# A change to a kernel

A Trainium2 kernel in Tile. Each change is traced through the code before it is run; then its result is given, and at the end why.

## The inputs

From the reference program:

~~~python
D_MODEL = 1024
BATCH = 1
SEQ = 256
DEPTH = 2
N_META = 16
HEAD_DIM = 64
N_Q_HEADS = 8
N_KV_HEADS = 2
GROUP = N_Q_HEADS // N_KV_HEADS
ATTN_WIDTH = N_Q_HEADS * HEAD_DIM
KV_WIDTH = N_KV_HEADS * HEAD_DIM
WINDOW = 128
BLOCK = 128
CONV_CH = D_MODEL // 2
CONV_WIDTH = 31
N_BUCKETS = 32
MAX_DISTANCE = 128
D_FF = 2816
N_EXPERTS = 8
TOP_K = 2
D_EXPERT = 1408
N_DENSE = (DEPTH + 1) // 2
N_MOE = DEPTH // 2
ALPHA = (2 * DEPTH) ** 0.25
BETA = (8 * DEPTH) ** -0.25
LN_EPS = 1e-5
Q_END = ATTN_WIDTH
K_END = Q_END + KV_WIDTH
V_END = K_END + KV_WIDTH
GLU_END = V_END + 2 * CONV_CH
GA_END = GLU_END + D_MODEL
GC_END = GA_END + D_MODEL
IN_WIDTH = GC_END
GRID_W = 64
CTX_LEN = 256
N_MIXERS = 2
N_HEADS = 16
HEAD_DIM_2 = D_MODEL // N_HEADS
NA_KH = 8
NA_KW = 16
NA_QCB = NA_KW
NA_KCB = 2 * NA_KW
WA_KV_HEADS = 4
WA_GROUPS = N_HEADS // WA_KV_HEADS
WA_WINDOW = 128
WA_BLOCK = 128
FFN_RES = 0.5
ROPE_BASE = 10000.0
N_MOD = 9
ALPHA_2 = (2 * DEPTH) ** 0.25
NEG_INF = -1e30
def setup_inputs(seed=0):
    out = dict(first_inputs(seed))
    for name, value in second_inputs(seed + 1).items():
        if name != "x":
            out[name + "_2"] = value
    return out
def setup_inputs(seed=0):
    import zlib
    import numpy as np
    out = dict(_drawn_inputs(seed))
    spreads = {}
    factors = {'conv_b': 4.659,
     'conv_ln_g': 14.112,
     'conv_ln_b': 26.286,
     'sinks': 23.664,
     'ctx_2': 121.39,
     'b_mod_2': 7.934,
     'na_rpb_2': 64.0,
     'wa_sinks_2': 143.894,
     'rel_bias': 2.817,
     'c_ctx_2': 3.21}
    for name, (base, spread) in spreads.items():
        noise = np.random.default_rng([zlib.crc32(name.encode()), seed]).standard_normal(out[name].shape)
        drawn = base * np.exp(spread * noise) if base else spread * noise
        out[name] = __import__('jax').numpy.asarray(drawn.astype(out[name].dtype))
    for name, factor in factors.items():
        out[name] = (out[name] * factor).astype(out[name].dtype)
    return out
~~~

## The kernel

This version passes the check below. Parts that the changes do not touch are left out, as marked.

~~~python
import functools
import itertools
import math
from contextlib import ExitStack, contextmanager, nullcontext
import numpy as np
import concourse.bass as bass
import concourse.tile as tile
from concourse import mybir
from concourse._compat import with_exitstack
from concourse.masks import make_identity
F32 = mybir.dt.float32
F32R = mybir.dt.float32r
# ... lines 13 to 15 left out
OP = mybir.AluOpType
PSUM = bass.MemoryType.PSUM
AX = mybir.AxisListType.X
P = 128
D = 1024
KD = D // P
SEQ = 256
N_META = 16
L = N_META + SEQ
CTX = 256
W2 = SEQ + CTX
LAT, CT = N_META, L
WID = 2 * L
NH1, NKV1 = 8, 2
NH2, NKV2 = 16, 4
HD = 64
WINDOW = 128
CONV_CH = 512
KC = CONV_CH // P
CONV_W = 31
PAD = CONV_W - 1
N_BUCKETS = 32
D_FF = 2816
NE = 8
D_EXP = 1408
GRID_W = 64
# ... lines 42 to 47 stand in the diff
       ("ln_g_2", 6 * D), ("ln_b_2", 6 * D)]
ALPHA = 4 ** 0.25
EPS = 1e-5
FFN_RES = 0.5
NEG = -1e30
NMOD = 9
WB = L + P
TOK1 = [(0, 16), (16, 128), (144, 128)]
# ... lines 56 to 58 left out
def shape_constants():
    c = {}
    d = np.arange(L)
# ... lines 62 to 65 left out
    onehot[bucket, L - 1 - d] = 1.0
# ... lines 67 to 80 left out
    col = np.where((j >= ws) & (j < ws + NA_KW), 0.0, -NEG).astype(np.float32)
    c["mask2"] = np.tile(col, (1, 6))
# ... lines 83 to 89 left out
    n = HD // 4
# ... lines 91 to 93 left out
    for i in range(P):
        dd = i % HD
        pos = (t // GRID_W if dd < HD // 2 else t % GRID_W).astype(np.float32)
        ang = (pos * inv[dd % n]).astype(np.float32)
        cs[i, :SEQ], cs[i, SEQ:] = np.cos(ang), np.sin(ang)
        if dd % (HD // 2) < n:
            rot[i + n, i] = -1.0
        else:
            rot[i - n, i] = 1.0
    c["rope"] = cs
    c["rot"] = rot
    tri = np.ones((P, 2 * P), np.float32)
# ... lines 106 to 111 stand in the diff
    def __init__(self, ctx, tc, a):
        self.tc, self.nc, self.a = tc, tc.nc, a
        self.cp = ctx.enter_context(tc.tile_pool(name="const", bufs=1))
        self.raws = ctx.enter_context(tc.tile_pool(name="raws", bufs=1))
        self.wp = ctx.enter_context(tc.tile_pool(name="weights", bufs=1))
        self.ps = ctx.enter_context(tc.tile_pool(name="psum", bufs=2, space=PSUM))
        self.px = None
# ... lines 119 to 125 stand in the diff
    @contextmanager
    def weights(self, parts):
        with ExitStack() as es:
            if parts > 2:
                wx = es.enter_context(self.pool("wx"))
                self.turns = itertools.cycle([(self.wp, 2), (wx, parts - 2)] + [(self.wp, 2)] * (parts == 3))
            else:
                self.turns = itertools.cycle([(self.wp, 2)])
            yield
    def unit(self, src, kc, ncol):
        nc = self.nc
        raw = self.raws.tile([P, kc, ncol], F32, name="raw", tag="raw", bufs=4)
        nc.sync.dma_start(out=raw, in_=src)
        wp, bufs = next(self.turns)
        w = wp.tile([P, 2, kc, ncol], F32R, name="wt", tag="wt", bufs=bufs)
        nc.scalar.activation(w[:, 0], raw, AF.Copy)
        nc.vector.tensor_sub(w[:, 1], raw, w[:, 0])
        return w[:, 0], w[:, 1]
    def wslice(self, w, k0, kc, c0, n):
        return w[k0 * P:(k0 + kc) * P, c0:c0 + n].rearrange("(k p) n -> p k n", p=P)
    def mm_ps(self):
        return self.pm.tile([P, 512], F32, name="mm", tag="mm", bufs=self.nmm)
    def tr_ps(self):
        return self.ps.tile([P, 512], F32, name="tr", tag="tr", bufs=2)
    def x_ps(self, tag, bufs=1):
        return self.px.tile([P, 512], F32, name=tag, tag=tag, bufs=bufs)
    def back_ps(self):
        return self.x_ps(*next(self.backs)) if self.backs else self.tr_ps()
    def s_ps(self):
        return self.x_ps("sc", self.nsc)
    def pv_ps(self):
        return self.x_ps("pv", self.npv)
    def wm_ps(self):
        return self.x_ps("wm")
    @contextmanager
    def main_banks(self, n):
        self.nmm = n
        with self.pool(f"mm{n}", space=PSUM) as self.pm:
            yield
    @contextmanager
    def banks(self, name):
        with self.pool(name, space=PSUM) as self.px:
            yield
    def mm3(self, out, hi, lo, uh, ul, first, last):
        nc = self.nc
        nc.tensor.matmul(out, hi, uh, start=first, stop=False)
        nc.tensor.matmul(out, hi, ul, start=False, stop=False)
        nc.tensor.matmul(out, lo, uh, start=False, stop=last)
    def prod(self, w, m, u, c0, n, kc, ku=0):
        pt = self.mm_ps()
        hi, lo = w
        for k in range(kc):
# ... lines 178 to 190 stand in the diff
        if scale == 1.0:
            nc.vector.tensor_sub(lo, src, hi)
        else:
            nc.vector.scalar_tensor_tensor(lo, src, scale, hi, op0=OP.mult, op1=OP.subtract)
    def stats(self, src, n, f):
        st = self.ln.tile([P, 2, 6], F32, name="st", tag="st", bufs=4)
        for i in range(f // 512):
            self.nc.vector.bn_stats(out=st[:n, i], in_=src(i))
        return st
    def moments(self, st, n, f):
        nc = self.nc
        mv = self.ln.tile([P, 3], F32, name="mv", tag="mv", bufs=4)
        nc.vector.bn_aggr(out=mv[:n, 0:2], in_=st[:n, :f // 512].rearrange("p a b -> p (a b)"))
        nc.vector.tensor_scalar(mv[:n, 1:2], mv[:n, 1:2], EPS, None, op0=OP.add)
        nc.gpsimd.tensor_tensor(mv[:n, 2:3], mv[:n, 1:2], self.mhalf[:n], op=OP.pow)
        return mv
    def center(self, xt, mv, n, f):
        nc = self.nc
        nc.vector.tensor_scalar(xt[:n, :f], xt[:n, :f], mv[:n, 0:1], mv[:n, 2:3],
                                op0=OP.subtract, op1=OP.mult)
    def to_tokens(self, r, cols, n, kc):
        nc = self.nc
        xt = self.ln.tile([P, kc * P], F32, name="xt", tag="xt", bufs=self.xtb)
        pts = []
        for h in range(kc // 4):
            pt = self.tr_ps()
            for k in range(4):
                nc.tensor.transpose(pt[:n, k * P:(k + 1) * P], r[:, 4 * h + k, cols:cols + n], self.ident)
            nc.scalar.activation(xt[:n, h * 512:(h + 1) * 512], pt[:n], AF.Copy)
            pts.append(pt)
        st = self.stats(lambda i: pts[i][:n], n, kc * P)
        self.center(xt, self.moments(st, n, kc * P), n, kc * P)
        return xt
    def to_features(self, xs, toks, kc, evac, later=None):
        b0 = toks[0][0]
        tot = toks[-1][0] + toks[-1][1] - b0
# ... lines 227 to 239 left out
    def norm(self, r, c0, toks, evac, kc=KD):
        xs = []
        for t0, n in toks:
            xs.append(self.to_tokens(r, c0 + t0, n, kc))
        self.to_features(xs, toks, kc, *(evac if isinstance(evac, tuple) else (evac,)))
        return xs
# ... lines 246 to 248 left out
        def evac(k, pt):
            t = self.ln.tile([P, 272], F32, name="ut", tag="ut", bufs=2)[:, :n]
            nc.scalar.activation(t, pt, AF.Identity, scale=g[:, k:k + 1], bias=b[:, k:k + 1])
            nc.vector.tensor_copy(u[0][:, k, sl], t)
            nc.vector.tensor_sub(u[1][:, k, sl], t, u[0][:, k, sl])
# ... lines 254 to 259 left out
    def consts(self):
        self.ident = self.cp.tile([P, P], F32, name="ident")
# ... lines 262 to 264 left out
    def params(self):
# ... lines 266 to 273 left out
        self.sk1 = cp.tile([P, 2, NH1], F32, name="sk1")
# ... lines 275 to 279 left out
    def scaled_params(self, pool):
        nc, a = self.nc, self.a
        hc = self.cp.tile([P, 2, 2, KC], F32, name="hc")
        self.half = hc
        for i in range(2):
            for j, nm in enumerate(("conv_ln_g", "conv_ln_b")):
                nc.vector.tensor_scalar(hc[:, i, j], self.col(nm, 4 * i, 4), 0.5, None, op0=OP.mult)
        self.dw = pool.tile([P, 2, KC, CONV_W], F32, name="dw")
        dw = self.dw.rearrange("p i k j -> p (i k j)")
        nc.sync.dma_start(out=dw, in_=a["taps"])
        nc.vector.tensor_scalar(dw, dw, 0.5, None, op0=OP.mult)
    def col(self, name, i=0, n=KD, scaled=False):
        c = self.at[name] + i
        return (self.colsA if scaled else self.cols)[:, c:c + n]
    def silu_c(self):
# ... lines 295 to 297 left out
        for t, nm in enumerate(("c_2", "c_ctx_2")):
            th = cp.tile([P, KD], F32, name=f"ct{t}")
            nc.scalar.activation(th, self.col(nm), AF.Tanh, scale=0.5)
            nc.vector.scalar_tensor_tensor(th, th, 1.0, self.col(nm), op0=OP.add, op1=OP.mult)
            nc.vector.tensor_scalar(s[:, :, t], th, 0.5, None, op0=OP.mult)
# ... lines 303 to 307 left out
            nc.vector.memset(self.unit2[:, t, t:t + 1], 1.0)
        self.md = tc.dram_tile([2, 2, NMOD * D], F32, name="md")
    def modulation(self, pool, i, q0, q1):
        nc, a, md, s = self.nc, self.a, self.md, self.csilu
        QW = 1536
# ... lines 313 to 319 stand in the diff
                                     start=k == 0, stop=k == KD - 1, tile_position=(0, 32 * j))
                if k < KD - 1:
                    yield
            ev = pool.tile([P, 384], F32, name="wme", tag="wme", bufs=2)
            nc.scalar.activation(ev, pt[:, :384], AF.Copy)
            for t in range(2):
                nc.gpsimd.dma_start(out=md[i, t, qd * QW:(qd + 1) * QW].rearrange("(j n) -> j n", j=4), in_=ev[t:P:32])
            yield
    def modulation_by_rows(self, i, q0, q1):
        nc, a, md = self.nc, self.a, self.md
        QW = 512
        for qd in range(q0, q1):
            acc = self.ln.tile([P, D], F32, name="macc", tag="xt", bufs=self.xtb).rearrange("p (t n) -> p t n", t=2)
            for k0 in range(0, KD, 4):
                raw = self.raws.tile([P, 4, QW], F32, name="raw", tag="raw", bufs=4)
                nc.sync.dma_start(out=raw, in_=self.wslice(a["w_mod_2"][i], 4 * (k0 // 4), 4, qd * QW, QW))
                for k in range(4):
                    for t in range(2):
                        c = self.csilu[:, k0 + k, t:t + 1]
                        if k0 + k == 0:
                            nc.vector.tensor_scalar(acc[:, t], raw[:, k], c, None, op0=OP.mult)
                        else:
                            nc.vector.scalar_tensor_tensor(acc[:, t], raw[:, k], c, acc[:, t], op0=OP.mult, op1=OP.add)
                if k0 == 0:
                    yield
            pt = self.tr_ps()
            for t in range(2):
                for j in range(4):
                    nc.tensor.matmul(pt[32 * j:32 * j + 32, :P], self.unit2[:, t], acc[:, t, j * P:(j + 1) * P],
                                     start=t == 0, stop=t == 1, tile_position=(0, 32 * j))
            ev = self.ln.tile([P, 272], F32, name="mev", tag="ut", bufs=2)[:, :P]
            nc.scalar.activation(ev, pt[:, :P], AF.Copy)
            for t in range(2):
                nc.gpsimd.dma_start(out=md[i, t, qd * QW:(qd + 1) * QW].rearrange("(j n) -> j n", j=4), in_=ev[t:P:32])
# ... lines 354 to 361 left out
        pt = self.tr_ps()
# ... lines 363 to 368 left out
    def fill(self, n=1):
        for _ in range(n):
            if self.mods is not None and next(self.mods, self) is self:
                self.mods = None
    def mcol(self, i, t, j):
        return self.mod[:, i, t, j * KD:(j + 1) * KD]
    def modulated(self, i, t, js, g, b, nm):
        nc = self.nc
        G = self.cp.tile([P, KD], F32, name=f"G{nm}")
        B = self.cp.tile([P, KD], F32, name=f"B{nm}")
# ... lines 379 to 383 left out
        nc.vector.scalar_tensor_tensor(B, sc, 1.0, b, op0=OP.add, op1=OP.mult)
# ... lines 385 to 389 left out
        for nm, src, shape in (("oh", "onehot", [N_BUCKETS, WB]), ("rb", "rel_bias", [N_BUCKETS, NH1]),
                               ("mask1", "mask1", [P, 432])):
# ... lines 392 to 394 left out
    def bias1_rows(self, bp):
        nc = self.nc
        oh, rb, _ = self.bias_in
        pt = self.tr_ps()
# ... lines 399 to 401 left out
    def bias1(self, B):
# ... lines 403 to 406 left out
        yield
        tiles = ((0, 16, L - 1, 16), (16, 144, L - 1 - 16, P), (160, 272, L - 1 - 144, P))
        for b0, n, x0, rows in tiles:
            nc.gpsimd.dma_start(out=B[:rows, :, b0:b0 + n],
                                in_=bass.AP(tensor=fd.tensor, offset=fd.offset + x0,
                                            ap=[[WB - 1, rows], [P * WB, NH1], [1, n]]))
        for b0, n, x0, rows in tiles:
            m = mask[:rows, b0:b0 + n].unsqueeze(1).to_broadcast([rows, NH1, n])
            nc.gpsimd.tensor_add(B[:rows, :, b0:b0 + n], B[:rows, :, b0:b0 + n], m)
        yield
    def embed(self):
# ... lines 418 to 420 left out
        for i, (t0, n) in enumerate(TOK1):
            xt = self.ln.tile([P, D], F32, name="xt", tag="xt", bufs=self.xtb)
            nc.sync.dma_start(out=xt[:n], in_=a["meta_tokens"] if i == 0 else x[:, i - 1])
            xs.append(xt)
            if i == 0:
                self.params()
        todo = []
        for (t0, n), xt in zip(TOK1, xs):
            mv = self.moments(self.stats(lambda i: xt[:n, i * 512:(i + 1) * 512], n, D), n, D)
            todo.append((xt, mv, n, D))
            if len(todo) > 1:
                self.center(*todo.pop(0))
        nc.vector.tensor_scalar(self.colsA, self.cols, ALPHA, None, op0=OP.mult)
# ... lines 434 to 547 stand in the diff
            nc.scalar.activation(th, pt, AF.Tanh, scale=self.half[:, i, 0, k:k + 1], bias=self.half[:, i, 1, k:k + 1])
            nc.vector.tensor_scalar(y, pt, self.col("conv_ln_g", 4 * i + k, 1), self.col("conv_ln_b", 4 * i + k, 1),
# ... lines 550 to 571 stand in the diff
            hid = []
            for c in range(0, fn, 2):
                m2 = min(2, fn - c)
                ua = self.unit(self.wslice(wa, 0, KD, ca + (f0 + c) * P, m2 * P), KD, m2 * P)
                uv = self.unit(self.wslice(wv, 0, KD, cv + (f0 + c) * P, m2 * P), KD, m2 * P)
                for m in range(m2):
                    pa = self.prod(ua, m, u, c0, n, KD)
                    pv = self.prod(uv, m, u, c0, n, KD)
                    t = pool.tile([P, n], F32, name="sl", tag="sl", bufs=2)
                    nc.scalar.activation(t, pa, AF.Silu)
                    if scale_by is not None:
                        nc.vector.tensor_mul(t, t, scale_by)
                    nc.vector.tensor_mul(t, t, pv)
                    hh = pool.tile([P, 1, n], F32R, name="hh", tag="hh", bufs=hbufs)
# ... lines 586 to 592 stand in the diff
                    pt = self.mm_ps()
                    for k in range(fn):
# ... lines 595 to 601 stand in the diff
            self.nc.vector.tensor_add(r, r, pt)
        return f
    def route(self, pool, rp, h32):
        nc, a = self.nc, self.a
        rt = rp.tile([P, KD, NE], F32, name="rt")
# ... lines 607 to 622 left out
        pt = self.mm_ps()
# ... lines 624 to 627 left out
        pt = self.mm_ps()
        for t in range(2):
            nc.tensor.transpose(pt[:, t * NE:(t + 1) * NE], lt[:, t * P:(t + 1) * P], self.ident[:NE, :NE])
# ... lines 631 to 639 left out
        pt = self.tr_ps()
# ... lines 641 to 698 left out
        args = (pool, pos, wgt, xh, xl)
# ... lines 700 to 703 left out
        cur, late = self.dispatch(*args, runs[0]), None
# ... lines 705 to 735 left out
        c0 = CT if todo[0][0] in (0, 4) else LAT
# ... lines 737 to 763 left out
        u, _, ws = cur
# ... lines 765 to 811 left out
    def ffn2(self, i, j, hA, n, after, cols=None, order=(0, 1)):
# ... lines 813 to 820 left out
        def evac(m, pt, g):
            for t, (c0, cn) in enumerate(gs):
                if g[0] <= c0 < g[0] + g[1]:
                    r = hA[:, m, c0:c0 + cn]
                    nc.vector.scalar_tensor_tensor(r, pt[:, c0 - g[0]:c0 - g[0] + cn], gates[t][:, m:m + 1], r,
                                                   op0=OP.mult, op1=OP.add)
# ... lines 827 to 844 left out
                hid = [[pool.tile([P, n], F32R, name=nm, tag=nm, bufs=8) for nm in ("hh", "hl")] for _ in range(fn)]
# ... lines 846 to 870 left out
    def ln2(self, i, j, hA, nxt):
        g, b = self.col("ln_g_2", (3 * i + j) * KD), self.col("ln_b_2", (3 * i + j) * KD)
        ga, ba = (self.col(nm, (3 * i + j) * KD, scaled=True) for nm in ("ln_g_2", "ln_b_2"))
        def f(t):
            G, B = self.modulated(nxt[0], t, nxt[1], g, b, f"{i}{j}{t}")
# ... lines 876 to 878 left out
    def stack_q(self, dst, src, scale=1.0):
# ... lines 880 to 890 left out
        q, kh, kl, bias, init = it["q"], it["kh"], it["kl"], it["bias"], it["init"]
        nk = kh.shape[-1]
        sp = self.s_ps()
        nc.tensor.matmul(sp[:, :nk], q, kh, start=True, stop=False)
        nc.tensor.matmul(sp[:, :nk], q, kl, start=False, stop=True)
        st = pool.tile([P, 4], F32, name="st4", tag="st4", bufs=6)
        m, rs, es, m1 = (st[:, j:j + 1] for j in range(4))
# ... lines 898 to 916 left out
        nch = it["kh"].shape[-1] // P
        tp = self.tr_ps()
        for c in range(nch):
            nc.tensor.transpose(tp[:, c * P:(c + 1) * P], Pt[:, c * P:(c + 1) * P], self.ident)
        src = tp[:, :nch * P].rearrange("p (c q) -> p c q", c=nch)
# ... lines 922 to 928 left out
        nch = it["kh"].shape[-1] // P
# ... lines 930 to 942 left out
                    PT = pool.tile([P, 4, SEQ], F32, name="PT", tag="PT", bufs=2)
# ... lines 944 to 955 left out
        def evac(m, pt, g):
            for t, (c0, cn) in enumerate(halves(n)):
                if g[0] <= c0 < g[0] + g[1]:
                    r = hA[:, m, c0:c0 + cn]
                    nc.vector.scalar_tensor_tensor(r, pt[:, c0 - g[0]:c0 - g[0] + cn], self.mcol(i, t, 5)[:, m:m + 1], r,
                                                   op0=OP.mult, op1=OP.add)
# ... lines 962 to 972 left out
        src = a["na_rpb_2"][0]
# ... lines 974 to 985 left out
        def fill(j, rest):
            if j < len(gens):
                n = -(-left[j] // rest)
                left[j] -= n
                for _ in itertools.islice(gens[j], n):
                    pass
# ... lines 992 to 994 left out
        for src, kc, ncol in srcs:
# ... lines 996 to 1000 left out
        pt = self.mm_ps()[:, :n]
# ... lines 1002 to 1009 left out
        pt = self.mm_ps()[:, :256]
# ... lines 1011 to 1039 left out
                        def q_evac(pt):
                            with self.ahead(HURRY if cn < W2 and c0 == 0 else 0):
                                for s in range(2):
                                    self.stack_q(hs[2 * m + s][0][:, c0:c0 + cn], pt[s * HD:(s + 1) * HD], -HD ** -0.5)
# ... lines 1044 to 1205 left out
    def final(self, hA, out):
# ... lines 1207 to 1213 left out
        todo = []
        for t0, n in TOK2:
# ... lines 1216 to 1222 left out
        for t0, pts, mv in todo:
            xt = self.ln.tile([P, D], F32, name="xt", tag="xt", bufs=self.xtb)
# ... lines 1225 to 1229 left out
    def run(self, out):
        a = self.a
        self.consts()
        with ExitStack() as es:
            hA = self.block1(es)
# ... lines 1235 to 1237 left out
            with self.ffn_phase(4):
                g, b, ga, ba = self.ln_cols("ln2", 1)
                G, B = self.modulated(0, 0, 0, g, b, "in0")
                self.norm(h2, 0, TOK2, self.affine_out(G, B, ga, ba, self.U, h2, 0, SEQ))
# ... lines 1242 to 1259 left out
    def ffn_phase(self, parts):
        with self.weights(parts), self.main_banks(3), self.banks("pf"), self.pool("ln2", side="right") as self.ln:
            self.lag, self.backs = 4, itertools.repeat(("tb", 3))
            yield
            self.lag, self.backs = 0, None
    def block1(self, es):
        nc, a = self.nc, self.a
        self.act = es.enter_context(self.pool("act", side="right"))
        hA = self.act.tile([P, KD, WID], F32, name="hA")
        u = self.V = [self.act.tile([P, KD, WID], F32R, name=f"u{s}") for s in range(2)]
        with ExitStack() as e1:
            e1.enter_context(self.main_banks(2))
            with ExitStack() as e2:
                e2.enter_context(self.banks("px1"))
                self.backs, self.lag = itertools.cycle([("sc", 2), ("sc", 2), ("pv", 1)]), 1
# ... lines 1275 to 1307 stand in the diff
                h32 = hA[:, :, CT:CT + SEQ]
                def h_evac(k, pt):
                    nc.vector.tensor_scalar(h32[:, k], pt, g[:, k:k + 1], b[:, k:k + 1],
                                            op0=OP.mult, op1=OP.add)
                    nc.scalar.activation(hA[:, k, LAT:CT], pt, AF.Identity, scale=ga[:, k:k + 1],
                                         bias=ba[:, k:k + 1])
                self.xtb = 2
                with self.pool("ln", side="right") as self.ln:
                    xs = self.norm(hA, LAT, TOK2, h_evac)
                    self.backs, self.lag = None, 0
                    self.moe(pool, xs, h32, hA)
        return hA
    def enter_ctx(self, hA):
# ... lines 1321 to 1323 left out
        for t in range(2):
            xt = self.ln.tile([P, D], F32, name="xc", tag="xt", bufs=self.xtb)
            nc.sync.dma_start(out=xt, in_=ctxp[:, t])
            xs.append(xt)
        G, B = self.modulated(0, 1, 0, None, None, "in1")
        ev = self.affine_out(G, B, None, None, self.V, None, CT, CTX)
        def later(k, pt):
            nc.scalar.activation(hA[:, k, CT:CT + CTX], pt, AF.Copy, scale=ALPHA)
        self.to_features(xs, TOK2, KD, ev, later)
    def ln_cols(self, nm, i):
        return [self.col(f"{nm}_{x}", i * KD, scaled=sc) for sc in (False, True) for x in ("g", "b")]
# ... lines 1335 to 1337 left out
_INS = ["x", "meta_tokens", "rel_bias", "w_in",
        "sinks", "w_attn_proj", "w_conv_proj", "w_out", "ln1_g", "ln1_b", "ffn_w_gate", "ffn_w_up", "ffn_w_down",
# ... lines 1340 to 1342 left out
def kernel(**inputs):
# ... lines 1344 to 1346 left out
    arrays, args = {}, {}
    for name in _INS:
        arr = np.ascontiguousarray(inputs[name])
        arrays[f"in_{name}_dram"] = arr
        args[name] = nc.dram_tensor(f"in_{name}_dram", arr.shape, mybir.dt.from_np(arr.dtype),
# ... lines 1352 to 1354 left out
    for name, arr in laid.items():
        arrays[f"in_{name}_dram"] = arr = np.ascontiguousarray(arr)
        args[name] = nc.dram_tensor(f"in_{name}_dram", arr.shape, mybir.dt.from_np(arr.dtype),
                                    kind="ExternalInput").ap()
    for name, arr in shape_constants().items():
        arrays[f"const_{name}_dram"] = arr
        args[name] = nc.dram_tensor(f"const_{name}_dram", arr.shape, mybir.dt.from_np(arr.dtype),
# ... lines 1362 to 1367 left out
~~~

## The check

Each version is built for the chip and then run in the instruction-level simulator with its race detector on. The run must end, and the outputs must be finite and agree with the reference within bounds. A version can fail by a data race, a semaphore race, a deadlock, NaN or inf, wrong values, a read of memory that it has not written, or a refusal by the build. The simulator fills memory that was never written with NaN and refuses most reads of bytes that still belong to an earlier tile. Tile gives a tile its slot at its first write; tiles of one tag take their slots in the order in which the code first writes them, while other ready work may be reordered; a deadlock over slots is found when the kernel is built.

## Change 1, to the kernel above

~~~diff
--- before.py
+++ after.py
@@ -42,6 +42,9 @@
 NA_KH, NA_KW = 8, 16
 NA_ROWS = 7
 HURRY = 600
+ATT1 = [(0, 16, 16, 0), (16, 128, 144, 16), (144, 128, 272, 160)]
+PACE = (1.7, 2.2)
+MIX = {mybir.EngineType.PE, mybir.EngineType.DVE, mybir.EngineType.Activation}
 FIRST = {mybir.EngineType.PE, mybir.EngineType.DVE, mybir.EngineType.Activation, mybir.EngineType.Pool}
 PAR = [("emb_ln_g", D), ("emb_ln_b", D), ("ln1_g", 2 * D), ("ln1_b", 2 * D), ("ln2_g", 2 * D), ("ln2_b", 2 * D),
        ("conv_b", 2 * CONV_CH), ("conv_ln_g", 2 * CONV_CH), ("conv_ln_b", 2 * CONV_CH), ("c_2", D), ("c_ctx_2", D),
@@ -106,6 +109,18 @@
     tri[:, :P] = np.arange(P)[:, None] < np.arange(P)[None, :]
     c["tri"] = tri
     return c
+class Feed:
+    def __init__(self, load, srcs):
+        self.unit, self.srcs, self.ready = load, iter(srcs), []
+    def load(self):
+        src = next(self.srcs, None)
+        if src:
+            self.ready.append(self.unit(*src))
+        return src
+    def get(self):
+        if not self.ready:
+            self.load()
+        return self.ready.pop(0)
 def halves(n):
     return [(0, SEQ), (SEQ, CTX)] if n == W2 else [(0, n)]
 class Net:
@@ -119,7 +134,6 @@
     xtb = 3
     lag = 0
     backs = None
-    nwm = 3
     nsc, npv = 2, 1
     def pool(self, name, **kw):
         return self.tc.tile_pool(name=name, bufs=1, reuse_waits="tile", **kw)
@@ -178,13 +192,6 @@
             self.mm3(pt[:, :n], hi[:, k, m * P:(m + 1) * P], lo[:, k, m * P:(m + 1) * P],
                      u[0][:, ku + k, c0:c0 + n], u[1][:, ku + k, c0:c0 + n], k == 0, k == kc - 1)
         return pt[:, :n]
-    def linear(self, w, col0, ncols, u, c0, n, evac, kc=KD, step=256):
-        for c in range(0, ncols, step):
-            nn = min(step, ncols - c)
-            wt = self.unit(self.wslice(w, 0, kc, col0 + c, nn), kc, nn)
-            for m in range(nn // P):
-                evac(c // P + m, self.prod(wt, m, u, c0, n, kc))
-            self.fill()
     def split(self, src, hi, lo, scale=1.0):
         nc = self.nc
         nc.scalar.activation(hi, src, AF.Copy, scale=scale)
@@ -313,7 +320,7 @@
         for qd in range(q0, q1):
             pt = self.wm_ps()
             for k in range(KD):
-                raw = pool.tile([P, QW], F32, name="wm", tag="wm", bufs=self.nwm)
+                raw = self.raws.tile([P, QW], F32, name="wm", tag="raw", bufs=4)
                 nc.sync.dma_start(out=raw, in_=a["w_mod_2"][i, k * P:(k + 1) * P, qd * QW:(qd + 1) * QW])
                 for j in range(4):
                     nc.tensor.matmul(pt[32 * j:32 * j + 32, :384], s[:, k, :], raw[:, j * 384:(j + 1) * 384],
@@ -434,114 +441,200 @@
         self.center(*todo.pop(0))
         return xs
     def attention1(self, i, pool, q, kT, vtok, B, o):
-        nc = self.nc
-        tiles = [(0, 16, 16, 0), (16, 128, 144, 16), (144, 128, 272, 160)]
-        for q0, n, nk, b0 in tiles[i:]:
-            for g in range(NKV1):
-                S, m, rs = [], pool.tile([P, 4], F32, name="m1", tag="m1", bufs=2), \
-                    pool.tile([P, 8], F32, name="rs1", tag="rs1", bufs=2)
-                for hh in range(4):
-                    h = 4 * g + hh
-                    po = (h % 2) * HD
-                    var = 0 if g * HD == po else 1
-                    sp = self.s_ps()
-                    nc.tensor.matmul(sp[:n, :nk], q[po:po + HD, h // 2, q0:q0 + n], kT[po:po + HD, var, :nk],
-                                     start=True, stop=True)
-                    sb = pool.tile([P, L], F32, name="sb", tag="sb", bufs=6)
-                    nc.vector.tensor_tensor_reduce(out=sb[:n, :nk], in0=sp[:n, :nk], in1=B[:n, h, b0:b0 + nk],
-                                                   scale=1.0, scalar=self.sk1[:n, i, h:h + 1], op0=OP.add,
-                                                   op1=OP.max, accum_out=m[:n, hh:hh + 1])
-                    S.append(sb)
-                sk = self.sk1[:n, i, 4 * g:4 * g + 4]
-                nc.vector.tensor_sub(rs[:n, 4:8], sk, m[:n])
-                nc.vector.tensor_scalar(m[:n], m[:n], -1.0, None, op0=OP.mult)
-                nc.scalar.activation(rs[:n, 4:8], rs[:n, 4:8], AF.Exp)
-                for hh in range(4):
-                    nc.scalar.activation(S[hh][:n, :nk], S[hh][:n, :nk], AF.Exp, bias=m[:n, hh:hh + 1],
-                                         accum_out=rs[:n, hh:hh + 1])
-                nc.vector.tensor_add(rs[:n, 0:4], rs[:n, 0:4], rs[:n, 4:8])
-                nc.vector.reciprocal(rs[:n, 4:8], rs[:n, 0:4])
-                pm = self.tr_ps()
-                nch = (nk - 16) // P
-                pts = []
-                for hh in range(4):
-                    nc.vector.tensor_scalar(S[hh][:n, :nk], S[hh][:n, :nk], rs[:n, 4 + hh:5 + hh], None, op0=OP.mult)
-                    nc.tensor.transpose(pm[:16, hh * P:hh * P + n], S[hh][:n, 0:16], self.ident[:n, :n])
-                PTm = pool.tile([16, 4, P], F32, name="ptm", tag="ptm", bufs=2)
-                nc.vector.tensor_copy(PTm[:, :, :n], pm[:16].rearrange("p (h q) -> p h q", h=4)[:, :, :n])
-                if nch:
-                    for hh in range(4):
-                        pb = self.tr_ps()
-                        for c in range(nch):
-                            nc.tensor.transpose(pb[:, c * P:c * P + n], S[hh][:n, 16 + c * P:16 + (c + 1) * P],
-                                                self.ident[:n, :n])
-                        PTb = pool.tile([P, 2, P], F32, name="ptb", tag="ptb", bufs=4)
-                        nc.scalar.activation(PTb[:, :nch].rearrange("p a b -> p (a b)"), pb[:, :nch * P], AF.Copy)
-                        pts.append(PTb)
-                for hp in range(2):
-                    po_ = self.pv_ps()
-                    for s in range(2):
-                        hh = 2 * hp + s
-                        out = po_[s * HD:(s + 1) * HD, :n]
-                        nc.tensor.matmul(out, vtok[:16, 0, g * HD:(g + 1) * HD], PTm[:, hh, :n],
-                                         start=True, stop=not nch)
-                        for c in range(nch):
-                            nc.tensor.matmul(out, vtok[:, 1 + c, g * HD:(g + 1) * HD], pts[hh][:, c, :n],
-                                             start=False, stop=c == nch - 1)
-                    self.split(po_[:, :n], o[0][:, 2 * g + hp, q0:q0 + n], o[1][:, 2 * g + hp, q0:q0 + n])
-                self.fill()
-    def mixer1(self, i, pool, hA, u, B):
-        nc, a = self.nc, self.a
+        states = [{} for _ in range(len(ATT1[i:]) * NKV1)]
+        keys = [(tl, g) for tl in ATT1[i:] for g in range(NKV1)]
+        args = (i, pool, q, kT, vtok, B, o)
+        stages = (self.scores1, self.turn1, self.values1)
+        for x in range(len(keys) + 2):
+            live = [stages[y](*args, *keys[x - y], states[x - y]) for y in (2, 1, 0) if 0 <= x - y < len(keys)]
+            while live:
+                for gen in list(live):
+                    if next(gen, self) is self:
+                        live.remove(gen)
+                    else:
+                        yield
+    def scores1(self, i, pool, q, kT, vtok, B, o, tl, g, st):
+        nc = self.nc
+        q0, n, nk, b0 = tl
+        S, m, rs = [], pool.tile([P, 4], F32, name="m1", tag="m1", bufs=3), \
+            pool.tile([P, 8], F32, name="rs1", tag="rs1", bufs=3)
+        for hh in range(4):
+            h = 4 * g + hh
+            po = (h % 2) * HD
+            var = 0 if g * HD == po else 1
+            sp = self.s_ps()
+            nc.tensor.matmul(sp[:n, :nk], q[po:po + HD, h // 2, q0:q0 + n], kT[po:po + HD, var, :nk],
+                             start=True, stop=True)
+            sb = pool.tile([P, L], F32, name="sb", tag="sb", bufs=8)
+            nc.vector.tensor_tensor_reduce(out=sb[:n, :nk], in0=sp[:n, :nk], in1=B[:n, h, b0:b0 + nk],
+                                           scale=1.0, scalar=self.sk1[:n, i, h:h + 1], op0=OP.add,
+                                           op1=OP.max, accum_out=m[:n, hh:hh + 1])
+            S.append(sb)
+            self.spend(0.12, 0.1 + nk * 0.00104)
+            if hh % 2:
+                yield
+        sk = self.sk1[:n, i, 4 * g:4 * g + 4]
+        nc.vector.tensor_sub(rs[:n, 4:8], sk, m[:n])
+        nc.vector.tensor_scalar(m[:n], m[:n], -1.0, None, op0=OP.mult)
+        nc.scalar.activation(rs[:n, 4:8], rs[:n, 4:8], AF.Exp)
+        for hh in range(4):
+            nc.scalar.activation(S[hh][:n, :nk], S[hh][:n, :nk], AF.Exp, bias=m[:n, hh:hh + 1],
+                                 accum_out=rs[:n, hh:hh + 1])
+        self.spend(0, 0.15)
+        yield
+        yield
+        nc.vector.tensor_add(rs[:n, 0:4], rs[:n, 0:4], rs[:n, 4:8])
+        nc.vector.reciprocal(rs[:n, 4:8], rs[:n, 0:4])
+        for hh in range(4):
+            nc.scalar.activation(S[hh][:n, :nk], S[hh][:n, :nk], AF.Copy, scale=rs[:n, 4 + hh:5 + hh])
+        self.spend(0, 0.2)
+        st["S"] = S
+    def turn1(self, i, pool, q, kT, vtok, B, o, tl, g, st):
+        nc = self.nc
+        q0, n, nk, b0 = tl
+        S, nch = st["S"], (nk - 16) // P
+        pm = self.tr_ps()
+        for hh in range(4):
+            nc.tensor.transpose(pm[:16, hh * P:hh * P + n], S[hh][:n, 0:16], self.ident[:n, :n])
+        self.spend(0.3, 0)
+        yield
+        PTm = pool.tile([16, 4, P], F32, name="ptm", tag="ptm", bufs=2)
+        nc.vector.tensor_copy(PTm[:, :, :n], pm[:16].rearrange("p (h q) -> p h q", h=4)[:, :, :n])
+        self.spend(0, 0.5)
+        st["PT"] = PTm, []
+        for hh in range(4 if nch else 0):
+            pb = self.tr_ps()
+            for c in range(nch):
+                nc.tensor.transpose(pb[:, c * P:c * P + n], S[hh][:n, 16 + c * P:16 + (c + 1) * P], self.ident[:n, :n])
+            self.spend(0.11 * nch, 0)
+            yield
+            PTb = pool.tile([P, 2, P], F32, name="ptb", tag="ptb", bufs=6)
+            nc.scalar.activation(PTb[:, :nch].rearrange("p a b -> p (a b)"), pb[:, :nch * P], AF.Copy)
+            st["PT"][1].append(PTb)
+    def values1(self, i, pool, q, kT, vtok, B, o, tl, g, st):
+        nc = self.nc
+        q0, n, nk, b0 = tl
+        PTm, pts = st["PT"]
+        nch = (nk - 16) // P
+        for hp in range(2):
+            po = self.pv_ps()
+            for s in range(2):
+                hh = 2 * hp + s
+                out = po[s * HD:(s + 1) * HD, :n]
+                nc.tensor.matmul(out, vtok[:16, 0, g * HD:(g + 1) * HD], PTm[:, hh, :n], start=True, stop=not nch)
+                for c in range(nch):
+                    nc.tensor.matmul(out, vtok[:, 1 + c, g * HD:(g + 1) * HD], pts[hh][:, c, :n],
+                                     start=False, stop=c == nch - 1)
+            self.spend(0.1 + 0.12 * nch, 0)
+            yield
+            self.split(po[:, :n], o[0][:, 2 * g + hp, q0:q0 + n], o[1][:, 2 * g + hp, q0:q0 + n])
+            self.spend(0, 0.2)
+    tp = tv = 0.0
+    def spend(self, pe, dve):
+        self.tp += pe
+        self.tv += dve
+    def mixer1_units(self, i):
+        a = self.a
         w = a["w_in"][i]
+        win = [768, 1280, 512, 0, 256, 1024, 1536] + [1792 + 256 * x for x in range(6)]
+        rest = [1792 + 256 * x for x in (6, 7)]
+        return [(self.wslice(w, 0, KD, c, 256), KD, 256) for c in win] + \
+            [(self.wslice(a["w_attn_proj"][i], 0, KC, c, 512), KC, 512) for c in (0, 512)] + \
+            [(self.wslice(w, 0, KD, c, 256), KD, 256) for c in rest] + \
+            [(self.wslice(a["w_conv_proj"][i], 0, KC, c, 512), KC, 512) for c in (0, 512)] + \
+            [(self.wslice(a["w_out"][i], 0, KD, c, 256), KD, 256) for c in range(0, D, 256)]
+    def mixer1(self, i, pool, hA, u, B, feed):
+        nc = self.nc
         c0, n = (0, L) if i == 0 else (N_META, SEQ)
         toks = TOK1 if i == 0 else [(t - N_META, m) for t, m in TOK1[1:]]
         q, acc = hA[:, 0:4, CT:CT + L], hA[:, 4:8, CT:CT + L]
         kT = pool.tile([P, 2, L], F32, name="kT", tag="kT")
         vT = pool.tile([P, L], F32, name="vT", tag="vT")
         vtok = pool.tile([P, 3, P], F32, name="vtok", tag="vtok")
-        def kv_evac(m, pt):
+        hp = pool.tile([P, KC, PAD + L], F32, name="hp", tag="hp")
+        nc.vector.memset(hp[:, :, 0:PAD], 0.0)
+        o = [self.V[1][:, 4 * s:4 * s + 4, CT:CT + L] for s in range(2)]
+        cT = [self.V[0][:, 4 * s:4 * s + 4, CT:CT + L] for s in range(2)]
+        gt = [pool.tile([P, KD, L], F32, name=f"gt{s}", tag=f"gt{s}") for s in range(2)]
+        mix = self.V
+        sides, taps, due = [], [], []
+        def tap(x):
+            k, j = divmod(x, CONV_W)
+            ac, h = acc[:, k, c0:c0 + n], hp[:, k, c0 + j:c0 + j + n]
+            if j == 0:
+                nc.vector.tensor_scalar(ac, h, self.dw[:, i, k, 0:1], self.col("conv_b", 4 * i + k, 1),
+                                        op0=OP.mult, op1=OP.add)
+            else:
+                nc.vector.scalar_tensor_tensor(ac, h, self.dw[:, i, k, j:j + 1], ac, op0=OP.mult, op1=OP.add)
+            self.spend(0, 0.41)
+        def drain(key):
+            for sd in [sd for sd in sides if sd[0] == key]:
+                for _ in sd[1]:
+                    pass
+                sides.remove(sd)
+        def val_evac(c, m, pt):
+            nc.scalar.activation(hp[:, 2 * c + m, PAD:], pt, AF.Copy)
+        def gate_evac(c, m, pt):
+            th = pool.tile([P, L], F32, name="th", tag="th", bufs=2)
+            nc.scalar.activation(th, pt, AF.Tanh, scale=0.5)
+            h = hp[:, 2 * c + m, PAD:]
+            nc.vector.scalar_tensor_tensor(h, th, 1.0, h, op0=OP.add, op1=OP.mult)
+            self.spend(0, 0.35)
+            taps.extend(range((2 * c + m) * CONV_W, (2 * c + m + 1) * CONV_W))
+        def v_steps():
+            tp = self.tr_ps()
+            for c, (t0, m_) in enumerate(TOK1):
+                nc.tensor.transpose(tp[:m_, c * P:(c + 1) * P], vT[:, t0:t0 + m_], self.ident)
+            self.spend(0.3, 0)
+            yield
+            nc.scalar.activation(vtok[:16, 0], tp[:16, 0:P], AF.Copy)
+            nc.scalar.activation(vtok[:, 1:3].rearrange("p a b -> p (a b)"), tp[:, P:3 * P], AF.Copy)
+        def kv_evac(c, m, pt):
             if m == 0:
                 nc.scalar.activation(kT[:, 0], pt, AF.Copy)
-                nc.vector.tensor_copy(kT[0:HD, 1], pt[HD:P])
-                nc.vector.tensor_copy(kT[HD:P, 1], pt[0:HD])
+                nc.scalar.activation(kT[0:HD, 1], pt[HD:P], AF.Copy)
+                nc.scalar.activation(kT[HD:P, 1], pt[0:HD], AF.Copy)
             else:
                 nc.scalar.activation(vT, pt, AF.Copy)
-                tp = self.tr_ps()
-                for c, (t0, m_) in enumerate(TOK1):
-                    nc.tensor.transpose(tp[:m_, c * P:(c + 1) * P], vT[:, t0:t0 + m_], self.ident)
-                nc.vector.tensor_copy(vtok[:16, 0], tp[:16, 0:P])
-                nc.vector.tensor_copy(vtok[:, 1:3].rearrange("p a b -> p (a b)"), tp[:, P:3 * P])
-        hp = pool.tile([P, KC, PAD + L], F32, name="hp", tag="hp")
-        nc.vector.memset(hp[:, :, 0:PAD], 0.0)
-        for c in range(2):
-            def val_evac(m, pt):
-                nc.scalar.activation(hp[:, 2 * c + m, PAD:], pt, AF.Copy)
-            def gate_evac(m, pt):
-                th = pool.tile([P, L], F32, name="th", tag="th", bufs=2)
-                nc.scalar.activation(th, pt, AF.Tanh, scale=0.5)
-                h = hp[:, 2 * c + m, PAD:]
-                nc.vector.scalar_tensor_tensor(h, th, 1.0, h, op0=OP.add, op1=OP.mult)
-            self.linear(w, 768 + 256 * c, 256, u, 0, L, val_evac)
-            self.linear(w, 768 + 512 + 256 * c, 256, u, 0, L, gate_evac)
-        self.linear(w, 512, 256, u, 0, L, kv_evac)
-        def q_evac(m, pt):
-            nc.scalar.activation(q[:, m, c0:c0 + n], pt, AF.Copy, scale=HD ** -0.5)
-        self.linear(w, 0, 512, u, c0, n, q_evac)
-        o = [self.V[1][:, 4 * s:4 * s + 4, CT:CT + L] for s in range(2)]
-        self.attention1(i, pool, q, kT, vtok, B, o)
-        gt = [pool.tile([P, KD, L], F32, name=f"gt{s}", tag=f"gt{s}") for s in range(2)]
-        for s in range(2):
-            def g_evac(m, pt):
-                nc.scalar.activation(gt[s][:, m, c0:c0 + n], pt, AF.Tanh, scale=0.5)
-            self.linear(w, 1792 + s * D, D, u, c0, n, g_evac)
-        for k in range(KC):
-            ac = acc[:, k, c0:c0 + n]
-            nc.vector.tensor_scalar(ac, hp[:, k, c0:c0 + n], self.dw[:, i, k, 0:1], self.col("conv_b", 4 * i + k, 1),
-                                    op0=OP.mult, op1=OP.add)
-            for j in range(1, CONV_W):
-                nc.vector.scalar_tensor_tensor(ac, hp[:, k, c0 + j:c0 + j + n], self.dw[:, i, k, j:j + 1], ac,
-                                               op0=OP.mult, op1=OP.add)
-        cT = [self.V[0][:, 4 * s:4 * s + 4, CT:CT + L] for s in range(2)]
+                sides.append(["v", v_steps(), 3, 0])
+        def q_evac(c, m, pt):
+            nc.scalar.activation(q[:, 2 * c + m, c0:c0 + n], pt, AF.Copy, scale=HD ** -0.5)
+            if c == m == 1:
+                drain("v")
+                sides.append(["attention", self.attention1(i, pool, q, kT, vtok, B, o), PACE[i], 0])
+        def g_evac(x, m, pt):
+            nc.scalar.activation(gt[x // 4][:, 2 * (x % 4) + m, c0:c0 + n], pt, AF.Tanh, scale=0.5)
+        def conv_norm():
+            todo = []
+            for t0, m in toks:
+                xt = self.ln.tile([P, KC * P], F32, name="xt", tag="xt", bufs=self.xtb)
+                pt = self.tr_ps()
+                for k in range(KC):
+                    nc.tensor.transpose(pt[:m, k * P:(k + 1) * P], acc[:, k, c0 + t0:c0 + t0 + m], self.ident)
+                self.spend(0.45, 0)
+                yield
+                nc.scalar.activation(xt[:m], pt[:m], AF.Copy)
+                mv = self.moments(self.stats(lambda _: pt[:m], m, KC * P), m, KC * P)
+                todo.append((xt, mv, m, KC * P))
+                self.spend(0, 0.8)
+            for x in todo:
+                yield
+                yield
+                self.center(*x)
+                self.spend(0, 0.55)
+            late = []
+            pt = None
+            tot = toks[-1][0] + toks[-1][1]
+            for k in range(KC + 1):
+                if k < KC:
+                    pt = self.back_ps()
+                    for (t0, m), (xt, *_) in zip(toks, todo):
+                        nc.tensor.transpose(pt[:, t0:t0 + m], xt[:m, k * P:(k + 1) * P], self.ident[:m, :m])
+                    self.spend(0.3, 0)
+                    late.append((k, pt[:, :tot]))
+                    yield
+                if k:
+                    conv_evac(*late.pop(0))
         def conv_evac(k, pt):
             th = pool.tile([P, L], F32, name="th", tag="th", bufs=2)[:, :n]
             y = pool.tile([P, L], F32, name="cy", tag="cy", bufs=2)[:, :n]
@@ -550,22 +643,75 @@
                                     op0=OP.mult, op1=OP.add)
             nc.vector.scalar_tensor_tensor(y, th, 1.0, y, op0=OP.add, op1=OP.mult)
             self.split(y, cT[0][:, k, c0:c0 + n], cT[1][:, k, c0:c0 + n], scale=0.5)
-        self.norm(acc, c0, toks, conv_evac, kc=KC)
-        mix = self.V
-        def pa_evac(m, pt):
-            g = gt[0][:, m, c0:c0 + n]
+            self.spend(0, 1.05)
+        def pa_evac(c, m, pt):
+            g = gt[0][:, 4 * c + m, c0:c0 + n]
             nc.vector.scalar_tensor_tensor(g, g, 1.0, pt, op0=OP.add, op1=OP.mult)
-        def pc_evac(m, pt):
+            self.spend(0, 0.41)
+        def pc_evac(c, m, pt):
+            m += 4 * c
             ga, g = gt[0][:, m, c0:c0 + n], gt[1][:, m, c0:c0 + n]
             nc.vector.scalar_tensor_tensor(g, g, 1.0, pt, op0=OP.add, op1=OP.mult)
             nc.vector.tensor_add(g, g, ga)
             self.split(g, mix[0][:, m, c0:c0 + n], mix[1][:, m, c0:c0 + n], scale=0.5)
-        self.linear(a["w_attn_proj"][i], 0, D, o, c0, n, pa_evac, kc=4, step=512)
-        self.linear(a["w_conv_proj"][i], 0, D, cT, c0, n, pc_evac, kc=4, step=512)
-        def r_evac(m, pt):
-            r = hA[:, m, c0:c0 + n]
+            self.spend(0, 1.05)
+        def r_evac(c, m, pt):
+            r = hA[:, 2 * c + m, c0:c0 + n]
             nc.vector.tensor_add(r, r, pt)
-        self.linear(a["w_out"][i], 0, D, mix, c0, n, r_evac)
+            self.spend(0, 0.35)
+        def all_taps():
+            while taps:
+                tap(taps.pop(0))
+            drain("conv")
+        win, h = (u, 0, L), (u, c0, n)
+        main = [(win, val_evac, 0), (win, gate_evac, 0), (win, kv_evac, 0), (h, q_evac, 0), (h, q_evac, 1),
+                (win, val_evac, 1), (win, gate_evac, 1)] + [(h, g_evac, x) for x in range(6)] + \
+            [((o, c0, n), pa_evac, x) for x in range(2)] + [(h, g_evac, x) for x in (6, 7)] + \
+            [((cT, c0, n), pc_evac, x) for x in range(2)] + [((mix, c0, n), r_evac, x) for x in range(4)]
+        ntap = 0
+        step = 0
+        for (src, t0, tn), evac, c in main:
+            wt = feed.get()
+            if evac is pa_evac:
+                drain("attention")
+            if evac is pc_evac:
+                all_taps()
+            if evac is r_evac and c == 0:
+                while due:
+                    _, ev, *x = due.pop(0)
+                    ev(*x)
+            kc = wt[0].shape[1]
+            for m in range(wt[0].shape[2] // P):
+                pt = self.mm_ps()[:, :tn]
+                for k in range(kc):
+                    self.mm3(pt, wt[0][:, k, m * P:(m + 1) * P], wt[1][:, k, m * P:(m + 1) * P],
+                             src[0][:, k, t0:t0 + tn], src[1][:, k, t0:t0 + tn], k == 0, k == kc - 1)
+                    self.spend(3 * (0.0 + tn * 0.000417), 0)
+                    step += 1
+                    while due and due[0][0] <= step:
+                        _, ev, *x = due.pop(0)
+                        ev(*x)
+                    if m == 0 and k == 2:
+                        if feed.load():
+                            self.spend(0, 2.2)
+                    for sd in list(sides):
+                        sd[3] += 1
+                        while sd[3] >= sd[2]:
+                            sd[3] -= sd[2]
+                            if next(sd[1], self) is self:
+                                sides.remove(sd)
+                                break
+                    while taps and self.tv + 0.2 < self.tp:
+                        tap(taps.pop(0))
+                        ntap += 1
+                        if ntap == KC * CONV_W:
+                            sides.append(["conv", conv_norm(), 2, 0])
+                due.append((step + 2, evac, c, m, pt))
+            if i == 0:
+                self.fill()
+        while due:
+            _, ev, *x = due.pop(0)
+            ev(*x)
     def swiglu(self, pool, wa, ca, wv, cv, wd, u, c0, n, out_evac, parts=PARTS, scale_by=None, hbufs=10):
         nc = self.nc
         for pi, (f0, fn) in enumerate(parts):
@@ -586,7 +732,6 @@
                     hl = pool.tile([P, 1, n], F32R, name="hl", tag="hl", bufs=hbufs)
                     self.split(t, hh[:, 0], hl[:, 0])
                     hid.append((hh, hl))
-                self.fill(1 + (c == 2))
             for c in range(0, D, 256):
                 wt = self.unit(self.wslice(wd, f0, fn, c, 256), fn, 256)
                 for m in range(2):
@@ -595,7 +740,6 @@
                         self.mm3(pt[:, :n], wt[0][:, k, m * P:(m + 1) * P], wt[1][:, k, m * P:(m + 1) * P],
                                  hid[k][0][:, 0], hid[k][1][:, 0], k == 0, k == fn - 1)
                     out_evac(pi, c // P + m, pt[:, :n])
-                self.fill()
     def add_evac(self, hA, c0, n):
         def f(pi, m, pt):
             r = hA[:, m, c0:c0 + n]
@@ -1275,33 +1419,37 @@
                 bpool = e2.enter_context(self.pool("bias", side="right"))
                 B = bpool.tile([P, NH1, 432], F32, name="bias1")
                 with self.weights(2), self.pool("bprep", side="right") as bp:
+                    feed = Feed(self.unit, self.mixer1_units(0))
                     with self.pool("ln") as self.ln:
                         with self.tc.manual_schedule(engines=FIRST):
                             self.bias1_in(bp)
                             xs = self.embed()
                             self.bias1_rows(bp)
+                            feed.load()
                             self.to_features(xs, TOK1, KD, *self.affine_out(*self.ln_cols("emb_ln", 0), u, hA, 0, L))
                             self.scaled_params(bpool)
                             self.silu_c()
                     self.mods = self.bias1(B)
-                    with self.pool("mix1") as pool, self.pool("lnc") as self.ln:
-                        self.mixer1(0, pool, hA, u, B)
+                    with self.pool("mix1") as pool, self.pool("lnc") as self.ln, self.tc.manual_schedule(engines=MIX):
+                        self.mixer1(0, pool, hA, u, B, feed)
                 mp = e2.enter_context(self.pool("modw", side="right"))
                 self.mods = self.modulation(mp, 0, 0, 2)
                 with self.weights(3):
                     with self.pool("ln") as self.ln:
                         self.norm(hA, 0, TOK1, self.affine_out(*self.ln_cols("ln1", 0), u, hA, 0, L))
-                    self.fill(4)
+                        self.fill(5)
                     with self.pool("ffn1") as pool:
                         self.swiglu(pool, a["ffn_w_gate"][0], 0, a["ffn_w_up"][0], 0, a["ffn_w_down"][0],
                                     u, 0, L, self.add_evac(hA, 0, L))
                 with self.weights(2):
+                    feed = Feed(self.unit, self.mixer1_units(1))
+                    feed.load()
                     with self.pool("ln") as self.ln:
                         self.norm(hA, 0, TOK1, self.affine_out(*self.ln_cols("ln2", 0), u, hA, 0, L))
-                    self.fill(4)
-                    with self.pool("mix1") as pool, self.pool("lnc") as self.ln:
-                        self.mixer1(1, pool, hA, u, B)
-                self.fill(96)
+                        self.fill(5)
+                    with self.pool("mix1") as pool, self.pool("lnc") as self.ln, self.tc.manual_schedule(engines=MIX):
+                        self.mixer1(1, pool, hA, u, B, feed)
+                self.fill(6)
             self.backs = itertools.cycle([("pg", 1), ("pu", 1), ("ga", 2), ("ga", 2)])
             g, b, ga, ba = self.ln_cols("ln1", 1)
             with self.weights(3), self.pool("moe") as pool, self.banks("pm"):
~~~

### Trace

1. Hunks in diff order, no judgement.
 - Constants `ATT1`, `PACE`, `MIX`; class `Feed` holds preloaded weight units (tags `raw`, `wt`).
 - `nwm` and `linear` go. `modulation` takes its 6 KiB rows from tag `raw`, 4 slots.
 - `attention1` becomes a generator over `scores1`, `turn1`, `values1` (tags `sb` 8, `m1`/`rs1` 3, `ptb` 6, PSUM `sc`, `tr`, `pv`).
 - `spend` adds to `tp` and `tv`; `mixer1_units` lists 23 units.
 - `mixer1` becomes a main loop with `due`, `sides`, `taps`, `ntap`.
 - `swiglu` loses its fills; `run`'s block 1 gets `Feed`, manual scheduling, and `fill(5)`, `fill(5)`, `fill(6)`.

2. Does `modulation(mp, 0, 0, 2)` still get fully emitted? Each `qd` yields for k = 0..6 and once after the DMA: 8, hence 16 in all. The fills are 5 + 5 + 6 = 16. The sixteenth `next` stops at the yield behind the second `md` write, so all the work is out. The `wm` bank is held through the first FFN, and no other tag uses it.

3. Is the bias complete before attention? `bias1` has two yields printed. `if i == 0: self.fill()` runs after every unit, so three fills finish it by unit 2. Attention is appended by `q_evac` with c == m == 1, which comes due in unit 5. Ordered.

4. Weight slots: `feed.get()` takes unit N, and `feed.load()` at m == 0, k == 2 writes unit N+1 into the slot of N-1, whose matmuls are already issued. The unit list order (768, 1280, 512, 0, 256, 1024, 1536, six gates, attn, two gates, conv, out) matches `main`: val, gate, kv, q, q, val, gate, g 0..5, pa, g 6..7, pc, r. Both have 13+2+2+2+4 = 23 entries.

5. PSUM `mm`, 2 slots, under program order: an evacuation is due at `step + 2`, inside k = 1 of the next m. Tile N+2 is first written after that, for kc = 8 and kc = 4 alike. No cycle there.

6. Attention slots: in a round, values of key x-2, turn of x-1 and scores of x interleave. `sb` holds 8 tiles; scores of x reuse the four of x-2, whose turn ended in the previous round. The seventh `ptb` reuses one read by `values1` at hp = 0, already emitted. `pv` has one slot: the split of hp 0 is emitted before the tile of hp 1. `tr` has one open tile at a time in `turn1`, and `v` is drained first. These close.

7. Operand legality: `AF.Copy` with `scale=rs[...]` is a [P,1] pointer scale, which the Trainium skill's ScalarE page allows for ACTIVATE. PSUM sources for ScalarE are legal.

8. Who writes `cT` before the pc units read it? Only `conv_evac`, called from `conv_norm()`, and that generator is created at one place:
 `ntap += 1; if ntap == KC * CONV_W: sides.append(["conv", conv_norm(), 2, 0])`.
 This stands inside `while taps and self.tv + 0.2 < self.tp`. The other consumer of taps is `all_taps`: `while taps: tap(taps.pop(0))`, then `drain("conv")`. It neither raises `ntap` nor appends the side. So does the paced loop run all 4 × 31 = 124 taps before unit 17, the first pc unit?

9. PE budget, layer 0, tn = 272, `tp` starting at 0. A k step spends 3 × 272 × 0.000417 = 0.3403. Each unit has 16 steps (2 × 8, or 4 × 4 for pa), so 17 units (0..16) give 92.55.
 Attention has 6 keys with nch 0,0,1,1,2,2:
 - scores 6 × 0.48 = 2.88
 - turn 1.8 + 0.44 × 6 = 4.44
 - values 2 × (0.6 + 0.72) = 2.64

 `v_steps` adds 0.3. Total `tp` = 102.81.

10. DVE spend other than taps, over the same units:
 - 17 loads × 2.2 = 37.4; every load returns a source, since units 1..17 of 23 remain to be loaded.
 - Gate evacuations 4 × 0.35 = 1.4.
 - Scores: per key 4 × (0.1 + nk × 0.00104) + 0.35, i.e. 0.817, 1.349, 1.882, twice each: 8.09.
 - Turn 6 × 0.5 = 3.0; values 6 × 0.4 = 2.4.
 - pa evacuations 8 × 0.41 = 3.28.

 Sum 55.57.

11. A tap runs only while `tv + 0.2 < tp`, so `tv` right after a tap stays below tp + 0.21. The tap count by the end of unit 16 is at most (102.81 + 0.21 - 55.57) / 0.41 = 115.7, so 115. The trigger needs 124. Could some other call move `tp`? `spend` is new in this diff, and every printed call before this point is counted. Could availability help? It only lowers the count.

12. First trips as a check: unit 0 spends 5.44 on PE and 2.2 on DVE with no taps. The gate evacuation for k = 0 comes during unit 1, and taps catch up. In a middle unit with no attention, 5.44 - 2.2 = 3.24 pays about 8 taps. The last trips in units 15 and 16 add the same, and around nine taps remain.

13. At unit 17 `all_taps()` emits the remaining taps, and `drain("conv")` finds no side with that key. `taps` is now empty, so `ntap` stays near 115 and `conv_norm` is never created. The next matmuls read `src[0][:, k, t0:t0+tn]` with src = `cT`, which is `self.V[0][:, 0:8, CT:CT + L]`, columns 272..543 of `u0`. In layer 0, `affine_out(..., u, hA, 0, L)` is called for columns 0..271; `o` lies in `V[1]`, and `mix` starts at column c0 = 0 and ends at 272. No printed line writes columns 272..543 of `V[0]` by then. The `act` pool is opened at the start of block 1 and its tile is long-lived, so those bytes were never written.

14. Consequence: the pc matmuls take never-written bytes (NaN fill in the simulator). Through `pc_evac` and `r_evac` these would reach `hA` and every output. Layer 1 with n = 256 has a smaller PE budget per unit for its h units, so it offers no rescue.

15. Weighing: the counts in steps 9 to 11 are pure Python arithmetic and hold on every schedule. No slot cycle or race was found before it. The forecast is failure by reading the unwritten `cT`; NaN on the way is the same event's symptom and ranks second as a label.

Verdict before the run: it reads memory that it has not written, or goes out of bounds (chance of passing: 5 in 100).

### Result

The version read memory that it had not written, or went out of bounds.

~~~text
RuntimeError: Attempt to read data for sbuf tensor u0_78 (id: 9) accessed memory that's uninitialized
~~~

## Trying a fix

Steps 8 to 13 found it: the uninitialized read of `u0_78` is the pc matmul on `cT`, `V[0]` from column 272. `all_taps` must create `conv_norm` when taps remain, and only once, because it runs before both pc units. No other printed generator has this slip.

~~~diff
--- before.py
+++ after.py
@@ -661,4 +661,6 @@
             self.spend(0, 0.35)
         def all_taps():
+            if taps:
+                sides.append(["conv", conv_norm(), 2, 0])
             while taps:
                 tap(taps.pop(0))
~~~

Nonempty `taps` at unit 17 means the paced trigger has not fired; the generator starts only at `drain("conv")`, after the last tap, and the second call finds `taps` empty. Its tiles fit: three `xt` slots, each `tr` tile evacuated before the next, and at most two open back banks with `pv` every third. The new risk is a fault that the early stop hid, in layer 1 or in the changed fill counts. Chance of passing: 85 in 100.

The patched version passed the check.

The pass confirms that starting `conv_norm` once from `all_taps` fills `cT` in both layers; the patched version was not run on a chip. The patch cures the fault. Where the fallback fires, the norm's transposes and evacuations are emitted as one block before the first pc unit, not interleaved with k steps. The append could also stand in `tap`, at its last index, with `ntap` dropped.

## Why change 1 failed

A matmul's operands must be written before it reads them: the rule comes from the stated check, by which a version can fail by a read of memory that it has not written. Before the change, `self.norm(acc, c0, toks, conv_evac, kc=KC)` stood unconditionally between the taps and the conv projection, so no pacing could skip it. By the code, a chip would be harmed too: its matmuls would take leftover bytes in place of the convolution branch (not run).

The trace in hindsight. The trace's forecast was right, and by the real cause. Steps 8 to 11 decided it: the sole creation point, then the budget, and their sums hold when recounted.

One argument does not hold. Step 14 dismisses layer 1 by its smaller PE budget per unit, but `tp` and `tv` carry over from layer 0. Without the convolution norm they carry about 6.87 to spare, and attention in layer 1 has four keys. By the same count, (97.01 + 6.87 + 0.21 - 52.14) / 0.41 = 126.7, so the bound does not exclude 124 taps there. Layer 1 offers no rescue because layer 0 reads `cT` first, so the forecast is untouched.

In the patched version the norm spends 2.55 on PE and 8.25 on DVE, which leaves about 1.17 to carry over. The bound for layer 1 is then 112, so both layers start the norm from `all_taps`, and the append in the paced loop is never reached.

The result settles that the read of `u0` is refused before any NaN reaches an output. The patched version shows that the slot orders of steps 4 to 6 build and run in the simulator. Step 13 leans on `affine_out` and step 3 on `bias1`, both partly left out.

To carry over. When work is paced by a budget and a fallback loop finishes the remainder, check that the follow-on stage is started from both loops, and count whether the paced loop alone can reach its trigger before the first reader.
